# A change to a kernel

A Trainium2 kernel in raw Bass. Each change is traced through the code before it is run; then its result is given, and at the end why.

## The inputs

From the reference program:

~~~python
D_MODEL = 1024
BATCH = 1
SEQ = 1024
DEPTH = 2
DEC_BATCH = 8
DEC_SEQ = 16
PAST_LEN = 1024
CHUNK = 64
Q_BLOCK = 128
N_EVEN = (DEPTH + 1) // 2
N_ODD = DEPTH // 2
DN_ALPHA = (2.0 * DEPTH) ** 0.25
DN_BETA = (8.0 * DEPTH) ** -0.25
LN_EPS = 1e-5
NORM_EPS = 1e-6
ROPE_THETA = 500000.0
MLA_HEADS = 8
MLA_Q_LORA = 256
MLA_KV_LORA = 256
MLA_NOPE = 64
MLA_ROPE = 32
MLA_V = 64
MLA_SCALE = (MLA_NOPE + MLA_ROPE) ** -0.5
RET_HEADS = 8
RET_DK = 64
RET_DV = 64
RET_THETA = 10000.0
GLA_HEADS = 4
GLA_DK = 64
GLA_DV = 128
GLA_LOW_RANK = 16
GLA_GATE_NORM = 16.0
SWA_HEADS = 8
SWA_KV_HEADS = 2
SWA_GROUP = SWA_HEADS // SWA_KV_HEADS
SWA_HD = 64
WINDOW = 128
WINDOW_CHUNKS = WINDOW // CHUNK
SWA_ROT = SWA_HD // 4
SWA_SCALE = SWA_HD ** -0.5
D_FF = 2816
CONV_W = 3
EVEN_SIZES = (MLA_Q_LORA, MLA_KV_LORA, MLA_ROPE, RET_HEADS * RET_DK, RET_HEADS * RET_DK, RET_HEADS * RET_DV, RET_HEADS * RET_DV)
IN_EVEN = sum(EVEN_SIZES)
IN_ODD = sum(ODD_SIZES)
~~~

The reference program's inputs, by name, type and shape:

~~~text
x_prompt: float32 [1, 1024, 1024]
x_sample: float32 [8, 16, 1024]
cache_mla_ckv: float32 [1, 8, 1024, 256]
cache_mla_kpe: float32 [1, 8, 1024, 32]
state_ret: float32 [1, 8, 8, 64, 64]
state_gla: float32 [1, 8, 4, 64, 128]
cache_swa_k: float32 [1, 8, 128, 2, 64]
cache_swa_v: float32 [1, 8, 128, 2, 64]
state_ffn_conv: float32 [2, 8, 2, 5632]
w_in_even: float32 [1, 1024, 2592]
mla_q_norm: float32 [1, 256]
mla_w_uq: float32 [1, 256, 768]
mla_kv_norm: float32 [1, 256]
mla_w_ukv: float32 [1, 256, 1024]
ret_norm: float32 [1, 512]
w_out_even: float32 [1, 1024, 1024]
w_in_odd: float32 [1, 1024, 2320]
gla_w_a2: float32 [1, 16, 256]
gla_b_a: float32 [1, 256]
gla_norm: float32 [1, 512]
swa_sinks: float32 [1, 8]
w_out_odd: float32 [1, 1024, 1024]
ffn_w_up: float32 [2, 1024, 5632]
ffn_conv_w: float32 [2, 3, 5632]
ffn_conv_b: float32 [2, 5632]
ffn_w_down: float32 [2, 2816, 1024]
ln_mix_g: float32 [2, 1024]
ln_mix_b: float32 [2, 1024]
ln_ffn_g: float32 [2, 1024]
ln_ffn_b: float32 [2, 1024]
~~~

## The kernel

This version passes the check below. Parts that the changes do not touch are left out, as marked.

~~~python
from contextlib import contextmanager
import numpy as np
import concourse.bass as bass
from concourse import mybir
F = mybir.dt.float32
R = mybir.dt.float32r
ACT = mybir.ActivationFunctionType
ALU = mybir.AluOpType
AX = mybir.AxisListType
P = 128
D = 1024
KD = D // P
# ... lines 13 to 90 left out
    def wait(self, pe, k, i=0):
# ... lines 92 to 104 left out
def phase_latents(c, M):
# ... lines 106 to 113 left out
    names = ("hi", "w_hi", "x_lo", "w_lo_pool", "w_lo_dve", "projected", "evacuated", "transposed", "latT_ready", "kpe_projected", "kpe_ready",
             "squares", "rstd", "normed", "consts", "stored", "dve", "act", "new_kept")
    (xh, wh, xlo, wlp, wlv, prj, ev, tr, tev, kp, kr, rs_in, rs_out, nd, ld, outs, dch, ach, kept) = (c.sem("lat_" + n) for n in names)
# ... lines 117 to 134 left out
    with nc.Block() as block:
        @block.sync
        def _(sp):
# ... lines 138 to 145 left out
            sp.wait_ge(nd, NT)
# ... lines 147 to 158 left out
        def _(pe):
# ... lines 160 to 167 left out
            def transposes(t):
                pe.wait_ge(nd, t + 1)
# ... lines 170 to 249 left out
        def _(dve):
# ... lines 251 to 263 left out
            def norm(n):
                dve.wait_ge(rs_out, n + 1)
                for t in range(HALVES[n].start, HALVES[n].stop):
# ... lines 267 to 270 left out
                    last.then_inc(nd, 1)
# ... lines 272 to 287 left out
            dve.wait_ge(nd, NT)
            nc.vector.tensor_copy(M.ckv_s[:], lat[:, TP, 256:512]).then_inc(kept, 1)
def phase_mla_prompt(c, M):
# ... lines 291 to 305 left out
    ORDER = (0, 3, 1, 4, 2, 5, 6, 7)
# ... lines 307 to 774 left out
        self.POOL, self.DVE = (0, 1, 2, 4, 5), (3, 6, 7)
# ... lines 776 to 795 left out
def phase_linear(c, block, ret, X, G):
# ... lines 797 to 826 left out
    S = c.sb(tag + "_state", [DK, 3, P])
# ... lines 828 to 836 left out
    names = ("consts", "chunk_used", "qk_ready", "vg_ready", "transposed", "qkT_ready", "scored", "pT_ready", "kv_done", "state_ready",
             "pv_done", "o_ready", "stats", "rstd", "turn_done", "vm_ready", "s0_loaded", "stored", "s1_ready", "dve", "act", "zeroed", "s0_used", "sc_ready", "s1_stored")
# ... lines 839 to 846 left out
    if True:
# ... lines 848 to 1057 left out
        def _(dve):
# ... lines 1059 to 1127 left out
            def centre(i, tiles):
                dve.wait_ge(orr, 9 * i + tiles[-1] + 1)
                if i + 1 < TURNS:
                    dve.wait_ge(pv, 9 * i + 9)
                    dve.sem_inc(s0u, 1)
                o = outputs_of(i, tiles).rearrange("p t (h d) -> p t h d", h=HH)
                if ret:
                    link(nc.vector.tensor_reduce(out=heads(tiles), in_=o, axis=AX.X, op=ALU.add))
                    link(nc.vector.tensor_scalar(heads(tiles), heads(tiles), -1.0 / dv, None, ALU.mult))
                    link(nc.vector.tensor_tensor(o, o, stats_of(tiles), ALU.add))
# ... lines 1138 to 1151 left out
            def norm_late(part):
                if part == 0:
                    centre(TURNS - 1, LATE)
# ... lines 1155 to 1164 left out
            for s in range(TILES + 2):
# ... lines 1166 to 1182 left out
                if s >= NT + 3:
                    i, p = (s - 3) // NT - 1, (s - 3) % NT
                    if p == 0:
                        centre(i, range(NT))
# ... lines 1187 to 1190 left out
                if s == TILES - 3:
                    centre(TURNS - 1, EARLY)
# ... lines 1193 to 1196 left out
def phase_swa(c, G, N):
# ... lines 1198 to 1230 left out
    ORDER = (TP,) + tuple(range(TP))
# ... lines 1232 to 1681 left out
class Norm:
    def __init__(self, c, tag, gain, bias, order=tuple(range(NT))):
# ... lines 1684 to 1689 left out
        names = ("eps", "stats", "std", "rstd", "normed", "scaled", "x_ready")
        self.ep, self.var, self.std, self.rs, self.nd, self.gd, self.xr = (c.sem(tag + s) for s in names)
# ... lines 1692 to 1695 left out
    def stats(self, dve, link, n):
        x, nc = self.row(n), self.nc
        for q in range(2):
            last = nc.vector.bn_stats(self.sts[:, q, :], x[:, q * 512:(q + 1) * 512])
        link(last)
        link(nc.vector.bn_aggr(self.mv[:, n % 2, :], self.sts[:].rearrange("p a b -> p (a b)")))
        dve.sem_inc(self.var, 1)
# ... lines 1703 to 1711 left out
    def rstd(self, dve, link, n):
        nc, mv = self.nc, self.mv
        dve.wait_ge(self.std, n + 1)
        link(nc.vector.reciprocal(mv[:, n % 2, 1:2], mv[:, n % 2, 1:2]))
        link(nc.vector.tensor_scalar(self.nb[:, n % 2:n % 2 + 1], mv[:, n % 2, 0:1], mv[:, n % 2, 1:2], -1.0, ALU.mult, ALU.mult))
        dve.sem_inc(self.rs, 1)
    def centre(self, dve, link, n, gain):
        x = self.row(n)
        link(self.nc.vector.scalar_tensor_tensor(x, x, self.mv[:, n % 2, 0:1], gain, ALU.subtract, ALU.mult))
    def finish(self, dve, link, n, bias, done):
        mv = self.mv[:, n % 2, 1:2]
        dve.wait_ge(self.std, n + 1)
        link(self.nc.vector.reciprocal(mv, mv))
        for b in range(2):
            x = self.row(n)[:, b * 512:(b + 1) * 512]
            last = self.nc.vector.scalar_tensor_tensor(x, x, mv, bias[b], ALU.mult, ALU.add)
        last.then_inc(done, 1)
    def normalise(self, act, n):
        act.wait_ge(self.rs, n + 1)
        x = self.row(n)
        self.nc.scalar.activation(x, x, ACT.Identity, bias=self.nb[:, n % 2:n % 2 + 1], scale=self.mv[:, n % 2, 1:2]).then_inc(self.nd, 1)
    def scale(self, pool, n):
        pool.wait_ge(self.nd, n + 1)
# ... lines 1735 to 1740 left out
def phase_trunk(c, block, layer, m, L, N):
# ... lines 1742 to 1782 left out
    ORDER = (TP, 0, 1, 2, 3, 4, 5, 6, 7)
# ... lines 1784 to 1790 left out
    def g_at(i, x):
        return (0 if x == 4 else P + x * P) if i in (M5, M3) else x * P
    def d_operand(g, i, k):
        return d12[g][k][:] if i in (M5, M6) else draw(k, {M2: 2, M3: 3, M1: 0, M7: 3, M4: 2}[i])
    def draw_row(k, odd):
        if k in draw_at:
            return draw_at[k][:, 2 * odd:2 * odd + 2, :]
        at = (0, 1, None, 2, 3)[k]
        return draw_xT[:, 4 * (at % 2) + 2 * odd:4 * (at % 2) + 2 * odd + 2, 576 * (at // 2):576 * (at // 2) + 512]
    mnorm = Norm(c, tag + "m_", mgb[:, 0, :], mgb[:, 1, :])
    fnorm = Norm(c, tag + "f_", fg[:], fb[:], ORDER)
    resid = A["x_in"] if layer == 0 else A["x1"]
    dst = A["x1"] if layer == 0 else A["o_y"]
    flat = lambda a, b: PS[:, a:b, :].rearrange("p b n -> p (b n)")
    names = ("gb_loaded", "x_used", "mix_transposed", "mixT_hi", "mixT_ready", "last_half", "projected",
             "x_transposed", "xT_hi", "xT_ready", "dve")
    (gl_, xu, mt, mh, ml, lh, om, xt, xh, xlo, dch) = (c.sem(tag + s) for s in names)
    xl = [c.sem(f"{tag}x_loaded{s}") for s in range(2)]
    xk = [c.sem(f"{tag}x_kept{t}") for t in range(0, NT, 2)]
    names = ("consts", "a_loaded", "b_loaded", "up_hi", "up_split", "up_done", "u_taken",
             "xT_kept", "t_ready", "t_hi", "t_lo", "w_sums", "w_hi", "w_lo", "product", "act_taken", "u11_taken", "dve_taken",
             "c0_ready", "conv_done", "halo_ready", "state_kept", "silu_done", "gated", "g_copied", "g_ready", "conv_link", "g_link",
             "s3_stored", "s24_stored", "odd_stored", "even_stored")
    (cl, la, lb, uh, us, um, ur, xf, tq, th, tl, sd, wh, wl, pr, ea, e11, ev,
     c0, cvd, hl, sk, si, gd, gc, gr, cch, gch, st3, st24, sto, ste) = (c.sem(tag + s) for s in names)
    names = ("g_hi", "g_lo", "d_sums", "d_hi", "d_lo", "b12_hi", "b12_lo", "rest_used", "step_done", "down_done", "added",
             "stored", "y_stored", "odd_normed", "norm_rows_in_psum")
    (ah, al, ts, bh, bl, b2h, b2l, ra, ds, dm, ad, outs, ys, fodd, rp) = (c.sem(tag + s) for s in names)
    if more:
        fxt, fxh, fxlo = (c.sem(tag + s) for s in ("fx_transposed", "fxT_hi", "fxT_ready"))
    gld = [c.sem(f"{tag}g{n}_loaded") for n in range(6)]
    dld = [c.sem(f"{tag}d{n}_loaded") for n in range(6)]
    rld = [c.sem(f"{tag}rest{n}_loaded") for n in range(2)]
    lab = (la, lb)
    LAST = NJ - 1
    STD = 2
    LOOP = NJ - STD - 2
    ORDER0 = ((1, 0), (1, 1), (0, 0), (0, 1), (1, 2), (1, 3), (0, 2), (0, 3))
    ORDER1 = tuple((ab, g) for ab in (1, 0) for g in range(4))
    BANK0 = (0, 1, 0, 1, 2, 3, 2, 3)
    BANK1 = (0, 1, 2, 3, 0, 1, 2, 3)
    END = 14 * (LAST - STD)
    M2, M5, M3, M1, M6, M7, M4 = range(7)
    WITH_SAMPLE = (M2, M5, M3, M1)
    ONTO = (M3, M6, M7, M4)
    STEPS = [(g, i, k) for g in range(2) for i in range(7) for k in range(len(GROUPS[g]))]
    AT_STEP = {x: n for n, x in enumerate(STEPS)}
    LAST_PRODUCT = AT_STEP[1, M4, 0]
    ends_product = lambda n: STEPS[n][2] == len(GROUPS[STEPS[n][0]]) - 1
    inner_steps = lambda n: len([x for x in range(n + 1) if not ends_product(x)])
    SUMS_IN = lambda g, i: {M3: (M6,), M1: (M7, M4) if g else (M7,), M6: () if g else (M4,)}.get(i, ())
    SUMS = [(g, x, k) for g in range(2) for i in range(7) for k in range(len(GROUPS[g])) for x in ((M5,) if i == M2 else SUMS_IN(g, i))]
    SUMMED_BY = {x: n + 1 for n, x in enumerate(SUMS)}
    tiles_of = lambda i: 5 if i in WITH_SAMPLE else 4
    PIECES = [(g, i, x) for g in range(2) for i in range(7) for x in range(tiles_of(i))]
    DONE = {x: n + 1 for n, x in enumerate(PIECES)}
    TAKEN = {x: n + 1 for n, x in enumerate(x for x in PIECES if x[1:] != (M5, 4))}
    FIRST_REST = AT_STEP[1, M2, 0]
    REST_STEPS = {FIRST_REST + x: n for n, x in enumerate((1, 2, 5, 6, 10, 11, 15, 16, 20))}
    def after(n):
        g, i, k = STEPS[n]
        return AT_STEP.get((g, i + 1, k) if i < M4 else (g + 1, 0, k))
    def before(n):
        g, i, k = STEPS[n]
        return AT_STEP.get((g, i - 1, k) if i else (g - 1, M4, k))
    def turn(g, i, x):
        return 15 * g + (0 if i == M2 else 5 if i in (M5, M3) else 10) + x
    def last_taken(n):
        g, r = divmod(n, 15)
        return TAKEN[(g, M2, r) if r < 5 else (g, M3, r - 5) if r < 10 else (g, M1, 4) if r == 14 else (g, M4, r - 10)]
    def step_over(eng, n):
        g, i, _ = STEPS[n]
        if ends_product(n):
            eng.wait_ge(dm, DONE[g, i, tiles_of(i) - 1])
        else:
            eng.wait_ge(ds, inner_steps(n))
    f_banks = lambda n: (1, 3, 1, 3, 6, 4, 2, 6, 4)[n]
    gain_rows = flat(6, 8)
    bias_rows = (PS[:, 5, :], PS[:, 0, :])
    if more:
# ... lines 1871 to 1879 stand in the diff
        if not isinstance(v, int) or v > 0:
            eng.wait_ge(sem, v)
    def pick(ap, j):
        return ap[j] if isinstance(j, int) else one(ap, j)
    def cols(j, a, n):
        return slice(j * a, j * a + n) if isinstance(j, int) else bass.ds(j * a, n)
    def col4(j, n):
        return slice(4 * j + n, 4 * j + n + 1) if isinstance(j, int) else bass.ds(4 * j + n, 1)
    def tile(t):
        return slice(t * P, (t + 1) * P)
    def by_k(ap):
        return ap.rearrange("p (k n) -> p k n", n=P)
    PLACE = (0, 576, 128, 704, 256, 832, 384, 960)
    def placed(x, ks, t):
        if t < TP:
            return x[:, ks, PLACE[t]:PLACE[t] + P]
        return x[:, ks, :].rearrange("p k (g n) -> p k g n", g=2)[:, :, :, 512:576]
    def mixT(part, ks, t):
        return (xTh, xTl)[part][:, ks, PLACE[t]:PLACE[t] + P] if t < TP else mx8[:, part, ks]
    def from_k(ap, t):
        return by_k(ap) if t < TP else ap.rearrange("p (k g n) -> p k g n", g=2, n=64)
    WIDTH = (256, 320)
    AT = (0, 256)
    prompt_u = lambda ab, p, g: u[:, ab, 2 + 512 * p:514 + 512 * p].rearrange("p (s g n) -> p s g n", s=2, g=2)[:, :, g]
    sample_u = lambda ab, g: u[:, ab, US:].rearrange("p (b t) -> p b t", b=NB)[:, 4 * g:4 * g + 4, 2:]
    as_prompt = lambda ap: ap[:, 0:256].rearrange("p (s n) -> p s n", s=2)
    as_sample = lambda ap: ap[:, 256:320].rearrange("p (b t) -> p b t", b=4)
    def to_u(ab, p, g, op):
        last = op(prompt_u(ab, p, g), as_prompt)
        return op(sample_u(ab, g), as_sample) if p else last
    x_banks = lambda t: 4 if t == NT - 2 else 6
    SUMMED = slice(0, 3), slice(3, 4)
    def whole(g, kh, ks=slice(0, 4)):
        x = XM[:, 0:TP, :].rearrange("p (t g) n -> p t g n", g=2)[:, :, g, 512 * kh:512 * kh + 512]
        return x.rearrange("p t (k n) -> p t k n", n=P)[:, :, ks]
    def ends(g, kh, ks=slice(0, 4)):
        return XM[:, TP, 512 * kh:512 * kh + 512].rearrange("p (k g n) -> p k g n", g=2, n=64)[:, ks, g]
    def in_tiles(ap):
        return ap[:, :, 0:512].rearrange("p k (t n) -> p t k n", n=P)
    X11, X12, X21, X22 = ([x[:, 4 * kh:4 * kh + 4, 576 * g:576 * g + 576] for x in (xTh, xTl)] for kh, g in ((0, 0), (0, 1), (1, 0), (1, 1)))
    T1x = X12
    T2x, T3x, T4x = ([x[:, hl_] for hl_ in range(2)] for x in (T2, T3, T4))
    A11, S2, A12, S3, S1, A22, S4 = range(7)
    PRODUCTS = ((A11, X11), (S2, T2x), (A12, X21), (S3, T3x), (S1, T1x), (A22, T4x), (S4, X22))
    BANK_OF = (0, 2, 0, 4, 6, 2, 6)
    both = lambda ap: ap.rearrange("p b (s n) -> p b s n", n=P)
    both_u = lambda ab, g: u[:, ab, 2:2 + SEQ].rearrange("p (b s g n) -> p b s g n", b=2, s=2, g=2)[:, :, :, g]
    if True:
        @block.sync
        def _(sp):
            def raw(j, order=(0, 1)):
                for ab in order:
                    sp.dma_start(wraw[:, ab, :], pick(A["w_up"][layer, :, ab], j)).then_inc(lab[ab], 16)
            def keep_x(t):
                sp.wait_ge(mnorm.xr, t + 1)
                sp.dma_start(A["x_mid"][layer][t], XM[:, t, :]).then_inc(xk[t // 2], 16)
            def store_even(j, p):
                sp.wait_ge(gr, j + 1)
                sp.dma_start(pick(A["g_mid"][layer], p)[:, 3328:3840], cv[:, 1, 2:514]).then_inc(st3, 16)
            def store_odd(j, p):
                sp.wait_ge(gr, j + 1)
                sp.wait_ge(gc, j + 1)
                to = pick(A["g_mid"][layer], p)
                sp.dma_start(to[:, 1792:3840].rearrange("p (h n) -> p h n", h=2)[:, :, 0:512],
                             cv[:, 1, 2:2 + SEQ].rearrange("p (h n) -> p h n", h=2)).then_inc(st24, 16)
                sp.dma_start(to[:, 1152:3456].rearrange("p (h n) -> p h n", h=2)[:, :, 0:512],
                             cv[:, 0, 2:2 + SEQ].rearrange("p (h n) -> p h n", h=2)).then_inc(sto, 16)
                sp.dma_start(to[:, 0:1152], gf[:, 0:1152]).then_inc(ste, 16)
                sp.dma_start(to[:, 1664:1792], gf[:, 1152:1280]).then_inc(ste, 16)
            def next_raw(w):
                sp.wait_ge(wl, 7 * (w - STD) + A22 + 1)
                sp.wait_ge(sd, 4 * (w - STD) + 4)
                raw(w + 1)
            def load_x(t):
                sp.dma_start(xin[:, t % 2, :], resid[t]).then_inc(xl[t % 2], 16)
            m.load(sp, 7)
            for t in range(2):
                m.split(sp, 4 + t)
                load_x(t)
            for half, n in enumerate(("ln_mix_g", "ln_mix_b")):
# ... lines 1960 to 2050 left out
            for n in STORE_ORDER:
# ... lines 2052 to 2056 left out
        def _(pool):
# ... lines 2058 to 2135 left out
            for n in range(LAST_PRODUCT):
# ... lines 2137 to 2139 left out
                if (g, i, k) == (1, M6, 3):
                    pool.wait_ge(gl_, 64)
                    fnorm.scale(pool, 0)
                if (g, i, k) == (1, M7, 0):
                    fnorm.add_bias(pool, nc.gpsimd, 0)
                if (g, i, k) == (1, M7, 1):
                    fnorm.scale(pool, 1)
                if (g, i, k) == (1, M7, 2):
                    fnorm.add_bias(pool, nc.gpsimd, 1)
            for n in range(2, NT - len(WHOLE)):
                fnorm.scale(pool, n)
                fnorm.add_bias(pool, nc.gpsimd, n)
# ... lines 2152 to 2157 left out
        def _(pe):
# ... lines 2159 to 2258 left out
            def f_t(n):
# ... lines 2260 to 2262 left out
                elif n == 4:
                    pe.wait_ge(fodd, len(WHOLE))
# ... lines 2265 to 2334 left out
        def _(act):
# ... lines 2336 to 2548 left out
            for n in range(LAST_PRODUCT):
# ... lines 2550 to 2560 left out
                if (g, i, k) == (1, M6, 0):
                    fnorm.early_root(act)
                if (g, i, k) == (1, M6, 1):
                    fnorm.root(act, 0)
                if (g, i, k) == (1, M6, 2):
                    fnorm.normalise(act, 0)
                if (g, i, k) == (1, M6, 3):
                    act.wait_ge(gl_, 64)
                    act.wait_ge(ad, TAKEN[1, M1, 4])
                    nc.scalar.activation(gain_rows, fg[:], ACT.Copy)
                if (g, i, k) == (1, M6, 4):
                    for b in range(2):
                        nc.scalar.activation(bias_rows[b], fb[:, b * 512:(b + 1) * 512], ACT.Copy).then_inc(rp, 1)
                if (g, i, k) == (1, M7, 0):
                    fnorm.root(act, 1)
                if (g, i) == (1, M7) and 1 <= k <= 3:
                    fnorm.normalise(act, k)
                    fnorm.root(act, k + 1)
# ... lines 2579 to 2589 left out
            fnorm.normalise(act, 4)
            for n in (5, 6):
                fnorm.root(act, n)
                if not by_dve(n):
                    fnorm.normalise(act, n)
            if more:
                f_hi(0)
            fnorm.root(act, 7)
            fnorm.root(act, 8)
# ... lines 2599 to 2606 left out
        def _(dve):
            link = Chain(dve, dch)
            mnorm.set_eps(dve)
            fnorm.set_eps(dve)
# ... lines 2611 to 2629 left out
            for t in range(NT):
# ... lines 2631 to 2642 left out
                mnorm.stats(dve, link, t)
                mnorm.rstd(dve, link, t)
# ... lines 2645 to 2794 left out
                n = GROUPS[g][k]
                dve.wait_ge(b2h, n + 1)
                nc.vector.tensor_tensor(b12[n % 2][:, 1, :], draw(k, 1), f32(b12[n % 2][:, 0, :]), ALU.subtract).then_inc(b2l, 1)
            def take_product(g, i, x):
                t = TP if x == 4 else x if i in (M2, M3, M1, M6) else 4 + x
                half = 1 if i in (M3, M6) or i in (M5, M7) else 0
                fresh = g == 0 and i in (M2, M5, M3, M4)
                dve.wait_ge(dm, DONE[g, i, x])
                out, src = XM[:, t, 512 * half:512 * half + 512], PS[:, turn(g, i, x) % 8, :]
                if fresh:
                    nc.vector.tensor_copy(out, src).then_inc(ad, 1)
                else:
                    nc.vector.tensor_tensor(out, out, src, ALU.add).then_inc(ad, 1)
            def take_products(g, i):
                tiles = range(4 if i == M5 else tiles_of(i))
                if (g, i) != (0, M2):
                    dve.wait_ge(ad, TAKEN[g, i, 0] - 1)
                if g:
                    dve.wait_ge(ra, len([x for x in REST_STEPS if x < AT_STEP[g, i + 1, 0] - 1]))
                for x in tiles:
                    take_product(g, i, x)
            def add_rest(n, r):
                g, i, _ = STEPS[n]
                t = ORDER[r]
                dve.wait_ge(rld[r % 2], 16 * (r // 2 + 1))
                dve.wait_ge(ad, TAKEN[g, i, 3 if i == M5 else tiles_of(i) - 1] if ends_product(n) else TAKEN[g, i, 0] - 1)
                nc.vector.scalar_tensor_tensor(XM[:, t, :], rest[r % 2][:], ALPHA, XM[:, t, :], ALU.mult, ALU.add).then_inc(ra, 1)
            LATE_CONV = {(0, M5, 0): (1, 1), (0, M5, 2): (1, 0), (0, M3, 0): (0, 1), (0, M3, 2): (0, 0)}
            window(LAST, ((),) * 4)
            g_lo(0)
            g_lo(1)
            take_12(LAST)
            g_lo(2)
            d_sum(0, M5, 0)
            for n in range(3, 6):
                g_lo(n)
            for n in range(LAST_PRODUCT):
                g, i, k = STEPS[n]
                if ends_product(n):
                    take_products(g, i)
                if i == M4 and g == 0 and k == len(GROUPS[0]) - 1:
                    d_sum(1, M5, 0)
                if i == M2 and k + 1 < len(GROUPS[g]):
                    d_sum(g, M5, k + 1)
                for x in SUMS_IN(g, i):
                    d_sum(g, x, k)
                if after(n) is not None:
                    g_lo(after(n))
                if (g, i, k) in LATE_CONV:
                    conv(LAST, *LATE_CONV[g, i, k])
                if (g, i, k) == (0, M1, 1):
                    gate(LAST, 1)
                if i == M2 and k >= len(GROUPS[g]) - 2:
                    b12_lo(g, k - len(GROUPS[g]) + 2)
                if i == M5 and k + 2 < len(GROUPS[g]):
                    b12_lo(g, k + 2)
                if n in REST_STEPS:
                    add_rest(n, REST_STEPS[n])
                if (g, i, k) == (1, M6, 0):
                    dve.wait_ge(ad, TAKEN[1, M1, 4])
                    dve.wait_ge(ra, 1)
                    fnorm.stats(dve, link, 0)
                if (g, i, k) == (1, M6, 2):
                    fnorm.rstd(dve, link, 0)
                if (g, i, k) == (1, M6, 4):
                    dve.wait_ge(ra, NT)
                    dve.wait_ge(ad, TAKEN[1, M6, 0])
                    fnorm.stats(dve, link, 1)
                if (g, i) == (1, M7) and k <= 3:
                    fnorm.rstd(dve, link, k + 1)
                    if k < 3:
                        dve.wait_ge(ad, TAKEN[1, M6, k + 1])
                        fnorm.stats(dve, link, k + 2)
            def f_lo(n):
                dve.wait_ge(fxh, n + 1)
                nc.vector.tensor_tensor(xTl[:, :, tile(ORDER[n])], by_k(flat(f_banks(n), f_banks(n) + 2)), f32(xTh[:, :, tile(ORDER[n])]), ALU.subtract).then_inc(fxlo, 1)
            def f_take(x):
                take_product(1, M4, x)
                dve.wait_ge(ad, TAKEN[1, M4, x])
            dve.wait_ge(rp, 2)
# ... lines 2875 to 2889 stand in the diff
                dve.wait_ge(bl, len(STEPS))
                f_lo(0)
            fnorm.finish(dve, link, 7, bias_rows, fodd)
            fnorm.centre(dve, link, 8, gain_rows)
            if more:
                f_lo(1)
            fnorm.finish(dve, link, 8, bias_rows, fodd)
            if more:
                for n in range(2, NT):
                    f_lo(n)
class Bag:
    pass
def build(nc, A, mask_columns, stages=99):
    c = Ctx(nc, A)
    c.at = mask_columns
    c.xTh = c.sb("xT_hi", [P, KD, TOK], R)
    c.xTl = c.sb("xT_lo", [P, KD, TOK], R)
    c.XM = c.sb("x_or_mix", [P, NT, D])
    c.ident = c.sb("ident", [P, P])
    c.PS = nc.alloc_psum_tensor("psum", [P, 8, 512], F)
    c.masks = c.sb("masks", list(A["masks"].shape))
    def run(phase, *args):
        with nc.cleanup_on_exit():
            phase(c, *args)
    aligned = lambda: (nc.sbuf_base + 31) // 32 * 32
    W = Bag()
    W.w = Split(c, "retw", KD, 512, lambda i, k: A["w_ret"][i, k], base=aligned())
    W.prj, W.raw = c.sem("ret_projected"), 6
    with nc.cleanup_on_exit():
        M = Bag()
        M.latT = c.sb("latT", [P, 4, TOK])
        M.KT = c.sb("mla_kT", [P, TOK + 512])
        M.T = c.sb("mla_tab", [P, TOK])
        M.ckv_s = c.sb("ckv_new", [P, 256])
        M.wq = c.sb("mla_wq", [P, 2, 2, P])
        M.wk = c.sb("mla_wk", [P, 2, 2, NOPE])
        M.wl = c.sem("mla_w_loaded")
        M.kl = [c.sem(f"cacheT_loaded{b}") for b in range(2)]
        run(phase_latents, M)
        M.qabs = c.sb("q_abs", [P, 2, MLA_H, P])
        M.qpe = c.sb("q_pe", [P, MLA_H, P])
        M.wuv = c.sb("w_uv", [P, 2, 512])
        M.cache_end = c.sb("cacheT_end", [P, 512])
        if stages > 1:
            run(phase_mla_prompt, M)
        if stages > 2:
            run(phase_mla_sample, M, W)
    N = Bag()
    N.start = aligned() + 32
    N.w = Split(c, "swaw", KD, 400, lambda i, k: A["w_swa"][1, k], base=N.start + 18944, halves=N.start + 33792)
    N.ld, N.hi, N.lo = (c.sem("swaw_first_" + n) for n in ("loaded", "hi", "lo"))
    with nc.cleanup_on_exit():
        c.sb("ret_pad", [P, max(aligned() - nc.sbuf_base, 4) // 4])
        X = MixWeights(c, 0, aligned())
        with nc.Block() as block:
            phase_trunk(c, block, 0, X, phase_linear(c, block, True, X, W), N)
    with nc.cleanup_on_exit():
        G = Bag()
        G.dec = c.sb("gla_dec", [64, 96])
        G.decs = c.sb("gla_decs", [64, 32])
        c.sb("gla_pad", [P, max(aligned() - nc.sbuf_base, 4) // 4])
        base = aligned()
        G.eB = c.sb("gla_eB", [P, NT, 256])
        G.eN = c.sb("gla_eN", [P, NT, 256])
        G.w = Split(c, "glaw", KD, 384, lambda i, k: A["w_gla"][i, k], base=aligned())
        G.prj = c.sem("gla_projected")
        run(phase_swa, G, N)
        X = MixWeights(c, 1, base)
        with nc.Block() as block:
            phase_trunk(c, block, 1, X, phase_linear(c, block, False, X, G), None)
def rope_angles(pos, dim, theta):
    inv = (np.float32(1.0) / (np.float32(theta) ** (np.arange(0, dim, 2, dtype=np.float32) / np.float32(dim)))).astype(np.float32)
    ang = pos.astype(np.float32)[:, None] * inv[None, :]
    return np.cos(ang).astype(np.float32), np.sin(ang).astype(np.float32)
def constants():
    tok = np.arange(P)
    pos = np.concatenate([np.arange(SEQ), np.tile(PAST + np.arange(ST), NB)])
    stream = tok // ST
    out = {"ident": np.eye(P, dtype=np.float32)}
    m = {}
# ... lines 2970 to 3120 left out
~~~

## The check

Each version is built for the chip and then run in the instruction-level simulator with its race detector on. The run must end, and the outputs must be finite and agree with the reference within bounds. A version can fail by a data race, a semaphore race, a deadlock, NaN or inf, wrong values, a read of memory that it has not written, or a refusal by the build. The simulator fills memory that was never written with NaN and refuses most reads of bytes that still belong to an earlier tile.

## Change 1, to the kernel above

~~~diff
--- before.py
+++ after.py
@@ -1871,9 +1871,9 @@
         assert m.base == N.start, (m.base, N.start)
         nraw = [m.at(f"{tag}next_raw{k}", (8192, 9792, 31744)[k] if k < 3 else 90112 + 1600 * (k - 3), [P, 400]) for k in range(KD)]
     next_raw_of = lambda k: nraw[k][:]
-    WHOLE = (6, 7, 8)
+    WHOLE = (5, 6, 7, 8)
     by_dve = lambda n: n in WHOLE
-    STORE_ORDER = (0, 1, 2, 3, 6, 4, 7, 5, 8)
+    STORE_ORDER = (0, 1, 2, 3, 5, 6, 4, 7, 8)
     def normed(n):
         return (fodd if by_dve(n) else fnorm.xr), len([x for x in range(n + 1) if by_dve(x) == by_dve(n)])
     def ge(eng, sem, v):
@@ -2875,15 +2875,17 @@
             f_take(0)
             fnorm.stats(dve, link, 5)
             f_take(1)
-            fnorm.rstd(dve, link, 5)
+            dve.wait_ge(fnorm.nd, 5)
             fnorm.stats(dve, link, 6)
+            fnorm.centre(dve, link, 5, gain_rows)
+            fnorm.finish(dve, link, 5, bias_rows, fodd)
+            f_take(2)
+            dve.wait_ge(fodd, 1)
+            fnorm.stats(dve, link, 7)
             fnorm.centre(dve, link, 6, gain_rows)
-            f_take(2)
-            dve.wait_ge(fnorm.nd, 6)
-            fnorm.stats(dve, link, 7)
             fnorm.finish(dve, link, 6, bias_rows, fodd)
             f_take(3)
-            dve.wait_ge(fodd, 1)
+            dve.wait_ge(fodd, 2)
             fnorm.stats(dve, link, 8)
             fnorm.centre(dve, link, 7, gain_rows)
             if more:
~~~

### Trace

1. Hunk one: `WHOLE` gains 5, so `by_dve`, `normed`, `len(WHOLE)` and the Pool range change; `STORE_ORDER` becomes (0,1,2,3,5,6,4,7,8). Hunk two (DVE tail): `rstd(5)` goes and `wait_ge(fnorm.nd, 5)` enters; `centre(5)` and `finish(5)` are added; `f_take(2)`, `stats(7)` and `centre(6)` move; `nd >= 6` becomes `fodd >= 1`, and the wait before `stats(8)` becomes `fodd >= 2`. Touched: `mv` slots n % 2, `sts`, `nb`, XM rows, PSUM banks 0 and 5 to 7.

2. Rows. `ORDER` is (8,0,...,7), so n=5,6,7,8 are tiles 4,5,6,7. `take_product(1, M4, x)` writes tile 4+x, half 0. Takes 0,1,2,3 still precede stats 5,6,7,8, each closed by `dve.wait_ge(ad, TAKEN[1, M4, x])`.

3. ACT side. The n=5 pass of `for n in (5, 6)` now does `root(5)` only. Normalises run for 0 to 4, so `nd` ends at 5. `rstd` runs for 0 at M6 and k+1 = 1..4 at M7, so `rs` reaches 5, which is what `normalise(4)` awaits. Pool's `range(2, NT - len(WHOLE))` is 2,3,4, after 0 and 1; `scale(4)` needs nd 5. Counts agree.

4. Does `stats(6)` overwrite slot 0 under `normalise(4)`? The removed `rstd(5)` carried `std >= 6`, with `root(5)` behind `normalise(4)`. The new `wait_ge(fnorm.nd, 5)` is met only by the fifth normalise's completion. Covered directly, including `nb`.

5. Does `stats(5)` overwrite slot 1 under `normalise(3)`? `rstd(4)` waits std 5; `root(4)` follows `normalise(3)` on ACT, which the Trainium skill's TensorE page calls strict FIFO. That order is untouched.

6. Slot 1 at `stats(7)`: its last users are `centre(5)` and `finish(5)`. `finish(5)` waits std 6, takes the reciprocal through `link`, makes two in-place updates and raises `fodd` to 1. `wait_ge(fodd, 1)` stands before `stats(7)`. Slot 0 at `stats(8)`: `finish(6)` makes `fodd` 2, and the wait is 2. `fodd` has only the DVE increments of finish 5,6,7,8 in order, so no other increment can satisfy these waits.

7. Does `centre(5)` read a mean damaged by `stats(6)`? It reads `mv[:, 1, 0:1]`; `stats(6)` writes `mv[:, 0, :]`. The shared `sts` was read by `bn_aggr(5)`, passed through `link` before reuse. The reciprocal in `finish(5)` comes after std 6, and with `rstd(5)` removed it is the only one taken for n=5, so there is no double reciprocal.

8. PSUM. `gain_rows` is banks 6,7 and `bias_rows` banks 5,0. ACT writes gain then bias and increments `rp` twice; `dve.wait_ge(rp, 2)` precedes all tail uses. M4 takes use turns 25..28, banks 1,2,3,4, disjoint. `centre` and `finish` each have one PSUM tensor input, legal on VectorE.

9. Does the next transpose overwrite gain rows still in use? `f_banks` for n=0..3 gives pairs (1,2), (3,4), (1,2), (3,4), missing 0,5,6,7. n=4 takes 6,7 after `wait_ge(fodd, len(WHOLE))`, now 4, the completion of `finish(8)`. Bank 5 comes with n=5, later. The count grew along with the finishes. The guards for f_t 0 and 1 against the takes are in left-out lines; those takes keep their banks and mutual order.

10. Could a cycle arise? ACT: normalise 4, root 5, root 6, f_hi 0, root 7, root 8. DVE: stats 5; nd 5; stats 6; finish 5 (root 5); stats 7; finish 6 (root 6, before f_hi 0); take 3; stats 8; centre 7; f_lo 0 (f_hi 0); finish 7 (root 7); f_lo 1; finish 8 (root 8). The variance increments precede the corresponding std waits. The take of x=3 precedes f_lo 0, so a transpose waiting on a take finds it already issued. `nd >= 5` needs only rs 5, given at M7 k=3. No loop appears.

11. Stores. `normed(5)` is (fodd,1), `normed(6)` (fodd,2), `normed(4)` (xr,5), `normed(7)` (fodd,3), `normed(8)` (fodd,4). XM rows are finished and not rewritten in the printed tail. The printed `STORE_ORDER` lists every row once. The store body is left out.

12. Values: row 5 becomes (x-mean)*gain*rstd+bias, the same formula with different rounding. Both halves are covered by b=0,1.

13. Forecast: a pass. The riskiest access is `stats(7)` reusing `mv` slot 1, closed by `dve.wait_ge(fodd, 1)` after `finish(5)`; next is the slot 0 reuse, closed by nd 5. Residual doubt is a fixed count of `fodd`, `xr` or `nd` in left-out lines.

Verdict before the run: it passes the check (chance of passing: 88 in 100).

### Result

The version passed the check. It also gave the right result on a Trainium2 chip.

## Why change 1 passed

A near version failed with a data race:

~~~text
RaceCondition: Single-core race (core 0)
WRITE(tk0_f_mv) without proper synchronization with prior op READ(tk0_f_mv) which is Activation instruction #1201, but this WRITE is only synchronized with Activation instructions through #1200.
Prior Instruction I-12267 : ACT Activation wait:S[tk0_f_rstd]>=5 out=[dt.float32@x_or_mix_set+3072:[[9216, 128], [1, 1024]]] in=[dt.float32@x_or_mix_set+3072:[[9216, 128], [1, 1024]], dt.float32@tk0_f_negmean_set:[[2, 128], [1, 1]], dt.float32@tk0_f_mv_set+1:[[4, 128], [1, 1]], 0] func=ActivationFunctionType.Identity  update:S[tk0_f_normed]++1
[cut]
~~~

From that version to this one:

~~~diff
--- before.py
+++ after.py
@@ -2876,4 +2876,5 @@
             fnorm.stats(dve, link, 5)
             f_take(1)
+            dve.wait_ge(fnorm.nd, 5)
             fnorm.stats(dve, link, 6)
             fnorm.centre(dve, link, 5, gain_rows)
~~~

The most fragile place is `mv` slot 0. `fnorm.stats(dve, link, 6)` makes `bn_aggr` write `self.mv[:, n % 2, :]`, and `normalise(act, 4)` reads that slot as its `scale`. In the old order `fnorm.rstd(dve, link, 5)` stood before `stats(6)`. Its `dve.wait_ge(self.std, n + 1)` needed `root(5)`, which ACT issues after `fnorm.normalise(act, 4)`. The change removes that call, because `finish(5)` now takes the reciprocal itself, and puts `dve.wait_ge(fnorm.nd, 5)` there. Only normalises 0 to 4 raise `nd`, so 5 means `normalise(4)` has completed.

The near version lacks exactly that line. Its message names a write of `tk0_f_mv` against the read by ACT instruction I-12267, which waits `tk0_f_rstd` for 5 and raises `tk0_f_normed`. That is `normalise(4)`; the writer is likely the `bn_aggr` of `stats(6)`. The rule comes from the message: the write was ordered only through Activation #1200, one short of the reader #1201.

The later reuses are held by `dve.wait_ge(fodd, 1)` before `stats(7)` and `dve.wait_ge(fodd, 2)` before `stats(8)`. `pe.wait_ge(fodd, len(WHOLE))` grows to 4 with the fourth finish. Removing any of these three: not run.

The trace in hindsight. The forecast was right. Step 4 decided it: the removed `rstd(5)` carried the protection of slot 0, and `nd` 5 replaces it. Step 13 ranked slot 1 at `stats(7)` above slot 0; the near version shows a race on slot 0, though whether slot 1 would race without its wait is not run. Step 10's "needs only rs 5" rested on left-out ACT lines ahead of `normalise(4)`; the old `rstd(5)` already waited at that place for the later `root(5)`, and the pass settles that no deadlock arises. Steps 9, 11 and 13 left open the early transpose guards, the store body and any unseen fixed counts; the simulator pass shows no fault there for this version.

To carry over. When a row's work moves between engines and a call such as `rstd` is removed, list which earlier reader of the double-buffered slot its wait also covered, and check that a wait from which that reader's completion follows still stands before the slot's next write.
